# A change to a kernel

A Trainium2 kernel in raw Bass. Each change is traced through the code before it is run; then its result is given, and at the end why.

## The inputs

From the reference program:

~~~python
D_MODEL = 1024
BATCH = 1
SEQ = 512
DEPTH = 2
GRID_W = 64
CTX_LEN = 256
EPS = 1e-6
LN_EPS = 64e-5
MIX_W = D_MODEL
CHUNK = 128
A_GROUPS = 4
A_WIDTH = MIX_W // 2
A_GDIM = A_WIDTH // A_GROUPS
B_HEAD = 64
B_WIDTH = MIX_W // 2
B_HEADS = B_WIDTH // B_HEAD
DECAY_LORA = 64
AAA_LORA = 64
GATE_LORA = 128
C_WIDTH = MIX_W
C_HEADS = 4
C_HEAD = C_WIDTH // C_HEADS
QKV_BLOCK = 4
C_CHUNK = 128
D_FF = 2816
N_EVEN = (DEPTH + 1) // 2
N_ODD = DEPTH // 2
AB_IN = 2 * A_WIDTH + 3 * B_WIDTH + 2 * DECAY_LORA + 2 * AAA_LORA + GATE_LORA
C_IN = 2 * C_WIDTH + 4 * C_HEADS
_first_inputs = first_inputs
_narrow_inputs = first_inputs
DN_HEADS = 4
DN_DK = 128
DN_DV = 128
DN_QK = DN_HEADS * DN_DK
DN_V = DN_HEADS * DN_DV
DN_CONV = 5
CHUNK_2 = 64
N_DIR = 2
CF_WIDTH = 512
CF_CONV = 31
N_BRANCH = 2
D_IN = sum(SIZES)
_drawn_inputs = setup_inputs
def setup_inputs(seed=0):
    out = dict(first_inputs(seed))
    for name, value in second_inputs(seed + 1).items():
        if name != "x":
            out[name + "_2"] = value
    return out
def setup_inputs(seed=0):
    import zlib
    import numpy as np
    out = dict(_drawn_inputs(seed))
    spreads = {}
    factors = {'dn_norm_w_2': 3.445,
     'cf_conv_b_2': 8.0,
     'cf_ln_w_2': 5.789,
     'cf_ln_b_2': 8.0,
     'gate_b_2': 8.0}
    for name, (base, spread) in spreads.items():
        noise = np.random.default_rng([zlib.crc32(name.encode()), seed]).standard_normal(out[name].shape)
        drawn = base * np.exp(spread * noise) if base else spread * noise
        out[name] = __import__('jax').numpy.asarray(drawn.astype(out[name].dtype))
    for name, factor in factors.items():
        out[name] = (out[name] * factor).astype(out[name].dtype)
    return out
~~~

## The kernel

This version passes the check below. Parts that the changes do not touch are left out, as marked.

~~~python
from contextlib import ExitStack, contextmanager
import math
import concourse.bass as bass
from concourse import mybir
F32 = mybir.dt.float32
F32R = mybir.dt.float32r
U32 = mybir.dt.uint32
ALU = mybir.AluOpType
ACT = mybir.ActivationFunctionType
AX = mybir.AxisListType.X
P = 128
D = 1024
# ... lines 13 to 39 left out
    before = [s < t, s > t]
# ... lines 41 to 44 left out
    for lv in range(5):
# ... lines 46 to 66 left out
        for lv in range(5):
# ... lines 68 to 82 left out
        self.sem = sem
# ... lines 84 to 86 left out
        if who.turn is None or self not in who.per:
# ... lines 88 to 97 left out
    def wait_ge(self, sig, n=1):
        self.e.wait_ge(sig.sem, sig.due(self, n))
# ... lines 100 to 117 left out
def build(nc, A, out, ctx):
    SIGNALS.clear()
    V, S, G, M = nc.vector, nc.scalar, nc.gpsimd, nc.tensor
    def signal(name):
        q = Signal(ctx.enter_context(nc.semaphore(name)))
        q.label = name
        SIGNALS.append(q)
        return q
    def sb(name, n):
        return ctx.enter_context(nc.sbuf_tensor(name, [P, n], F32))
    def parts_at(name, n, before=0):
# ... lines 129 to 163 left out
    arena = sb("arena", ARENA)
# ... lines 165 to 189 left out
    scaled = signal("scaled_ready")
    moved = signal("inputs_moved")
    dve_step = signal("dve_step")
# ... lines 193 to 208 left out
    def link(e, step, ins):
        ins.then_inc(step.sem, 1)
        e.wait_ge(step)
# ... lines 212 to 217 left out
    def weights_sp(sp, w, n, start=0):
        def one(src, slot):
            sp.wait_ge(item_done)
            sp.e.dma_start(ring[slot][:, :], src).then_inc(landed[slot].sem, 16)
# ... lines 222 to 315 left out
    def rms_act(act, src, scratch, n, segs, rt, added=False, between=None):
        lo, hi = segs[0][0], segs[-1][0] + segs[-1][1]
        for k in range(n):
            if added:
                act.wait_ge(to_act)
            S.activation(scratch(k)[:, lo:hi], src(k)[:, lo:hi], ACT.Square).then_inc(sq_ready.sem, 1)
# ... lines 322 to 332 left out
    def rms_dve(dve, segs, rt, scale, eps=EPS):
        dve.wait_ge(sum_ready)
        for seg in segs:
            ins = V.tensor_scalar(rt[:, seg[0]:seg[0] + seg[1]], psum[4 + (seg[0] == 0)][:, 0:seg[1]], scale, eps,
# ... lines 337 to 351 left out
    def prenorm_dve(dve, segs, rt, weight=None):
        rms_dve(dve, segs, rt, 1.0 / D)
        lo, hi = segs[0][0], segs[-1][0] + segs[-1][1]
        for k in range(KD):
            if weight is None:
                V.tensor_tensor(hT[:, k, lo:hi], xT[:, k, lo:hi], rt[:, lo:hi], ALU.mult).then_inc(scaled.sem, 1)
# ... lines 358 to 360 left out
    def prenorm_act(act, segs, which):
        for k in range(KD):
            act.wait_ge(scaled)
            for seg in segs:
                t = hT[:, k, seg[0]:seg[0] + seg[1]]
                ins = S.activation(t, t, ACT.Identity, bias=mod_col(which + 1, k, seg), scale=mod_col(which, k, seg))
# ... lines 367 to 423 left out
    def ada_keep(act, n):
        act.wait_ge(ada_used, 4 * (ADA_SETS[n][1] - ADA_SETS[n][0]))
        S.activation(ada_rows(n), ADA_BANK[n], ACT.Identity).then_inc(ada_kept.sem, 1)
# ... lines 427 to 516 left out
    def mixer_ab_in_act(act):
# ... lines 518 to 535 left out
        tiles_act(act, 1, plain(lambda i: lora[:, 1, :], ACT.Identity))
        tiles_act(act, 1, plain(lambda i: lora[:, 2, :], ACT.Sigmoid))
        for i in range(12):
# ... lines 539 to 541 left out
            for seg in BOTH:
                ins = S.activation(raw_seg(i % 2, seg, 1), bank_of(act.tiles % 2, seg), ACT.Identity)
# ... lines 544 to 630 left out
    NCH = T // RC
# ... lines 632 to 663 left out
    def lora_act(act):
        for pair in range(6):
            act.wait_ge(values_turned)
            slot, at = pair // 2, 512 * (pair % 2)
            ins = S.activation(ring[slot][:, at:at + 512], psum[6 + pair % 2], ACT.Identity)
            if pair < 4:
                ins.then_inc(room_pe.sem, 1)
        for kind, d, j in LORA:
            act.wait_ge(prod_act)
            for seg in BOTH:
                src, a, b = bank_of(act.tiles % 2, seg), seg[0], seg[0] + seg[1]
                if kind == 2:
                    ins = S.activation(gT[:, j, a:b], src, ACT.Identity)
                elif kind == 0:
                    ins = S.activation(GT[d][:, j, a:b], src, ACT.Sigmoid, bias=cols("b_w0", 4 * d + j))
                else:
                    ins = S.activation(bT[d][:, j, a:b], src, ACT.Sigmoid, bias=cols("b_a0", 4 * d + j))
# ... lines 681 to 730 left out
    x_ready, nt_ready, xt_last = signal("inverse_ready"), signal("couplings_ready"), signal("turned_inverse_last")
# ... lines 732 to 753 left out
    def rwkv_pe(pe):
        def grams(i, s):
            if i:
                pe.wait_ge(xt_last)
# ... lines 758 to 904 left out
        pe.wait_ge(xt_last, 2)
# ... lines 906 to 911 left out
    def rwkv_act(act):
        def exps(i):
            for d in range(2):
# ... lines 915 to 917 left out
                S.activation(EM[d][:, :, 1 - d:65 - d], g, ACT.Exp, scale=-RDECAY)
                S.activation(PM[:, d], g, ACT.Exp, scale=RDECAY).then_inc(exps_ready.sem, 1)
        def keep_turned(i, s):
            act.wait_ge(turned)
            S.activation(XT[i % 2][:, 2 * s:2 * s + 2], psum[4][:, 256 * s:256 * s + 256]
                         .rearrange("p (j d t) -> p j d t", j=2, d=2), ACT.Identity).then_inc(xt_ready.sem, 1)
        def keep_half(s):
            act.wait_ge(p_done)
            S.activation(PS[:, s].rearrange("p d j t -> p d (j t)"), pair(s, 0, P), ACT.Identity)\
                .then_inc(p_ready.sem, 1)
        def keep_five(done, ready, d):
            act.wait_ge(done)
            S.activation(RS[:, d], four(psum[5], 256 * d), ACT.Identity).then_inc(ready.sem, 1)
        def keep_tokens(i, which):
            act.wait_ge(tok_done)
            for d in range(2):
                ins = S.activation((kdT, bT)[which][d][:, :, chunk_at(d, i)], four(TOKENS[which], 256 * d),
                                   ACT.Identity)
# ... lines 936 to 956 left out
    def rwkv_dve(dve):
# ... lines 958 to 999 left out
        def last_update(i, s):
            dve.wait_ge(dx_done)
            V.copy_predicated(XT[i % 2][:, 2 * s:2 * s + 2].rearrange("p j d t -> p j (d t)"),
                              last_mask.unsqueeze(1).to_broadcast([P, 2, P]),
                              psum[2 * s][:, 256:512].rearrange("p (j c) -> p j c", j=2)).then_inc(xt_last.sem, 1)
# ... lines 1005 to 1015 left out
        for i in range(NCH):
            more = i + 1 < NCH
# ... lines 1018 to 1025 left out
            if more:
# ... lines 1027 to 1030 left out
            if more:
# ... lines 1032 to 1037 left out
            if more:
                prepare_keys(i + 1, 1)
            next_update(1, 4)
            if more:
# ... lines 1042 to 1065 left out
    def rwkv_out_act(act):
        act.wait_ge(ms_ready)
        S.activation(ystat[:, 48:96], ystat[:, 48:96], ACT.Sqrt).then_inc(root_ready.sem, 1)
        for j in range(4):
            act.wait_ge(prod_act)
            for seg in BOTH:
                ins = S.activation(GT[1][:, j, seg[0]:seg[0] + seg[1]], bank_of(j % 2, seg), ACT.Identity,
                                   bias=cols("b_ln_b", j), scale=cols("b_ln_g", j))
# ... lines 1074 to 1098 left out
    def keep(dst, segs, func=ACT.Identity):
# ... lines 1100 to 1137 left out
    def ffn_act(act, layer, segs):
        lo, hi = segs[0][0], segs[-1][0] + segs[-1][1]
        with act.repeat(KF // 2, {item_done: 4, conv_ready: 2, pair_free: 2}) as t:
            for q in range(2):
# ... lines 1142 to 1144 left out
                for seg in segs:
                    if seg[0]:
                        ins = S.activation(grid_at(q, 1, 1), bank_of(par, seg).rearrange("p (r c) -> p r c", c=COLS),
                                           ACT.Identity)
                    else:
                        ins = S.activation(line[q][:, 1:1 + CTX], bank_of(par, seg), ACT.Identity)
                ins.then_inc(tile_read.sem, 1)
                act.wait_ge(item_done)
                for seg in segs:
                    ins = S.activation(bside[q][:, seg[0]:seg[0] + seg[1]], bank_of(1 - par, seg), ACT.Identity)
# ... lines 1155 to 1220 left out
    def split_high_act(act, item, high):
        slot = item % SLOTS
        act.wait_ge(landed[slot], 16)
        S.activation(high[slot], ring[slot][:, :], ACT.Identity).then_inc(w_high_ready.sem, 1)
# ... lines 1225 to 1229 left out
    def latent_up_act(act, first):
# ... lines 1231 to 1234 left out
        for t in range(KF):
# ... lines 1236 to 1241 left out
            S.activation(grid_at(q, 1, 1), a, ACT.Identity)
            S.activation(grid_room(q), a, ACT.Identity, scale=cols("ffn_conv", KF * 13 + t)).then_inc(a_read.sem, 1)
# ... lines 1244 to 1278 left out
    NL = LAT // MC
# ... lines 1280 to 1300 left out
    RA, RB, RX, RW, RK = (rows.take(T) for _ in range(5))
# ... lines 1302 to 1307 left out
    def mlstm_load_sp(sp):
        for dst, src in ((mmask[:, 0:4 * P], A["delta_masks"][:, 0:4 * P]), (diag4, A["delta_masks"][:, NDC:NDC + P]),
                         (gcols, A["gate_cols"]), (bdw.rearrange("p a n o -> p (a n o)"), A["qkv_blocks"])):
            sp.e.dma_start(dst, src).then_inc(extra_in.sem, 16)
# ... lines 1312 to 1315 left out
    def mlstm_in_act(act):
        def evict(i, p):
            for seg in BOTH:
                ins = S.activation(xmT[:, i, seg[0]:seg[0] + seg[1]], bank_of(p, seg), ACT.Identity)
# ... lines 1320 to 1326 left out
        def gates(i, p):
            for seg in BOTH:
                a, b = seg[0], seg[0] + seg[1]
                S.activation(RA[0:64, a:b], bank_of(p, seg)[0:64], ACT.Identity, bias=gcols[0:64, 0:1])
                ins = S.activation(RX[64:128, a:b], bank_of(p, seg)[64:128], ACT.Identity, bias=gcols[64:128, 0:1])
            return ins
        tiles_act(act, 1, gates)
    def shift3_dve(dve, src, dst, w, segs, step):
        for seg in segs:
            a, b = seg[0], seg[0] + seg[1]
            ins = V.tensor_scalar(dst[:, a:b], src[:, a:b], w(1), None, ALU.mult)
        link(dve, step, ins)
        for seg in segs:
            a, b = seg[0], seg[0] + seg[1]
            ins = V.scalar_tensor_tensor(dst[:, a + 1:b], src[:, a:b - 1], w(0), dst[:, a + 1:b], ALU.mult, ALU.add)
        link(dve, step, ins)
        for seg in segs:
            a, b = seg[0], seg[0] + seg[1]
            ins = V.scalar_tensor_tensor(dst[:, a:b - 1], src[:, a + 1:b], w(2), dst[:, a:b - 1], ALU.mult, ALU.add)
# ... lines 1346 to 1352 left out
    def mlstm_mid_pe(pe):
        for n in range(KD):
            pe.wait_ge(made)
            w = bdm[n % 2]
            for src, m in ((xmT, 2), (xcT, 1)):
                pe.wait_ge(tile_read)
                for c in range(NC6):
                    p = pe.tiles % 2
                    dst = psum[2 * p + 1][:, P * c:P * c + P] if c < 2 else psum[2 * p][:, P * (c - 2):P * (c - 1)]
                    ins = M.matmul(dst, src[:, n, P * c:P * c + P], w[:, P * m:P * m + P], start=True, stop=True)
# ... lines 1363 to 1382 left out
    def mlstm_mid_act(act):
# ... lines 1384 to 1386 left out
        S.activation(RW[r, :], RW[r, :], ACT.Exp, scale=-1.0).then_inc(to_dve.sem, 1)
        act.wait_ge(to_act)
        S.activation(RW[r, :], RW[r, :], ACT.Ln).then_inc(to_dve.sem, 1)
        for n in range(KD):
            for what, scale in (("v", 1.0), ("k", C_SCALE)):
                act.wait_ge(prod_act)
                p, dst = act.tiles % 2, vtk if what == "v" else ktk
                S.activation(dst[:, 0:2, P * n:P * n + P], psum[2 * p + 1][:, 0:256].rearrange("p (c f) -> p c f", c=2),
                             ACT.Identity, scale=scale)
                S.activation(dst[:, 2:6, P * n:P * n + P], psum[2 * p][:, :].rearrange("p (c f) -> p c f", c=4),
                             ACT.Identity, scale=scale).then_inc(tile_read.sem, 1)
# ... lines 1398 to 1400 left out
            S.activation(qstage(n), psum[2 * p][:, :], ACT.Identity)
            S.activation(kqT[:, n, :], psum[2 * p + 1][:, :], ACT.Identity, scale=C_SCALE).then_inc(tile_read.sem, 1)
            act.tiles += 1
        act.wait_ge(to_act)
        S.activation(RW[r, :], RW[r, :], ACT.Exp, scale=-1.0)
        S.activation(RX[r, :], RX[r, :], ACT.Exp, scale=-1.0)
        S.activation(mrow[r, 12:18], mrow[r, 12:18], ACT.Exp, scale=-1.0)
# ... lines 1408 to 1411 left out
    def mlstm_mid_dve(dve):
# ... lines 1413 to 1441 left out
        for i in range(NC6):
            for d, q in enumerate((slice(0, 32), slice(32, 64))):
                c = mchunk(d, i)
                src, dst = RA[q, P * c:P * c + P], RK[q, P * c:P * c + P]
                if d:
                    src, dst = src[:, ::-1], dst[:, ::-1]
                end = P * c + (0 if d else P - 1)
                link(dve, dve_step, V.tensor_tensor_scan(dst, RM[q, 0:P], src, mrow[q, c:c + 1], ALU.mult, ALU.max))
# ... lines 1450 to 1515 left out
    def mlstm_scan_act(act):
        def first(u):
# ... lines 1518 to 1521 left out
            S.activation(kwb[u % 2], ktk[:, c, 256 * h:256 * h + 256], ACT.Identity, scale=ctk[:, c, 3, d, h:h + 1])\
                .then_inc(made_act.sem, 1)
            if c >= 2:
                act.wait_ge(to_act)
                S.activation(eb[u % 2], tb[u % 2], ACT.Exp, bias=ctk[:, c, 0, d, h:h + 1], scale=-1.0)\
                    .then_inc(to_dve.sem, 1)
        def second(u):
            i, d, h = UNITS[u]
            c = mchunk(d, i)
            if c >= 2:
                act.wait_ge(prod_read)
                S.activation(t1b[u % 2], psum[4 * (u % 2) + 1][:, 256:512], ACT.Identity,
                             scale=ctk[:, c, 1, d, h:h + 1]).then_inc(to_dve.sem, 1)
# ... lines 1535 to 1593 left out
    def mlstm_out_act(act):
        for n in range(KD):
            S.activation(xcT[:, n, CTX:T], xcT[:, n, CTX:T], ACT.Identity, scale=cols("c_skip", n))\
# ... lines 1597 to 1619 left out
    ktok, vtok2, oacc = (droom.take(NL * 512).rearrange("p (c h v) -> p c h v", c=NL, h=4) for _ in range(3))
# ... lines 1621 to 1628 left out
    gl, beta, gx, Gc, Gt, eG, kdc, dl = (cols4() for _ in range(8))
# ... lines 1630 to 1639 left out
    RHd, STd, KDC, DM, XTd, AT0, AT1, LT0, LT1, QD0, QD1 = ([f4() for _ in range(2)] for _ in range(11))
    AT, LT, QD = ([[a[d], b[d]] for d in range(2)] for a, b in ((AT0, AT1), (LT0, LT1), (QD0, QD1)))
    PMd, X64 = ([sroomd.take(256).rearrange("p (h t) -> p h t", h=4) for _ in range(2)] for _ in range(2))
    Xd, XTs = ([sroomd.take(128).rearrange("p (h t) -> p h t", h=4) for _ in range(2)] for _ in range(2))
    nbeta = flat(wab)[:, 0:32].rearrange("p (c m) -> p c m", c=NL)
# ... lines 1645 to 1669 left out
    def delta_load_sp(sp, l):
        if l == 0:
            sp.e.dma_start(dmask, A["delta_masks"][:, 0:NDC]).then_inc(extra_in.sem, 16)
        for dst, src in ((wab, A[f"ab_cols{l}"]), (alog, A[f"decay_rows{l}"].partition_broadcast(P))):
            sp.e.dma_start(dst, src).then_inc(extra_in.sem, 16)
    assert aroom.at <= HH_D and HH_D + 2 * L8 <= ARENA and WH_FFN + 4 * D <= ARENA
    def delta_split_act(act, ready, high):
        for k in range(KD):
            if ready:
                act.wait_ge(to_act)
            S.activation(high[:, k, :], hT[:, k, CTX:T], ACT.Identity).then_inc(to_dve.sem, 1)
# ... lines 1681 to 1768 left out
    def delta_in_act(act, l):
        first = block_starts["delta", l]
        split_high_act(act, first + 1, wh_d)
        def decays():
# ... lines 1773 to 1776 left out
            link(act, act_step, S.activation(gl, gl, ACT.Exp, scale=-1.0))
            S.activation(gl, gl, ACT.Ln, bias=ones[:, 0:1]).then_inc(gl_act.sem, 1)
        def keep_turned(n):
            act.wait_ge(turn_done)
            dst = (vtok2 if n < 4 else ktok)[:, :, n % 4, :]
            S.activation(dst, TURN_BANK[n % 2].rearrange("p (c v) -> p c v", c=NL), ACT.Identity)\
                .then_inc(turn_read.sem, 1)
        for i in range(24):
# ... lines 1785 to 1791 left out
            elif m is None:
                S.activation(fraw[i % 2][:, 2:2 + LAT], bank, ACT.Identity)
                ins = S.activation(qkvT[:, j, :], bank, ACT.Identity, scale=cols("qkv_conv", 12 * (5 * l + 2) + j))
            elif i % 2:
                ins = S.activation(cpad[m][:, 15:15 + LAT], bank, ACT.Identity)
# ... lines 1797 to 1802 left out
            if i == 0:
                act.wait_ge(ab_summed)
                S.activation(sqb[1], psum[6][:, :], ACT.Identity).then_inc(ab_kept.sem, 1)
# ... lines 1806 to 1818 left out
            if i == 7:
                act.wait_ge(cum_ready)
                S.activation(eG, Gc, ACT.Exp)
                S.activation(kdc, kdc, ACT.Exp)
                link(act, act_step, S.activation(dl, Gt, ACT.Exp))
            if i == 14:
                act.wait_ge(ms_ready)
                S.activation(roots, roots, ACT.Sqrt).then_inc(root_ready.sem, 1)
            if i - 1 in TURN_AFTER:
                for n in range(2):
                    keep_turned(TURN_AFTER[i - 1] + n)
        sq_used.skip(act, 2)
        val_used.skip(act, 2)
    def delta_prenorm_dve(dve, l):
        rms_dve(dve, LATENT, drt, 1.0 / D)
        for k in range(KD + 1):
            if k < KD:
                V.scalar_tensor_tensor(hT[:, k, CTX:T], xT[:, k, CTX:T], cols("norm_w", 8 * l + k), drt[:, CTX:T],
                                       ALU.mult, ALU.mult).then_inc(to_act.sem, 1)
            if k:
                dve.wait_ge(to_dve)
                V.tensor_tensor(hl_d[:, k - 1, :], hT[:, k - 1, CTX:T], hh_d[:, k - 1, :].bitcast(F32), ALU.subtract)                    .then_inc(h_ready.sem, 1)
    def delta_in_dve(dve, l):
        first = block_starts["delta", l]
        split_low_dve(dve, first + 1, wh_d)
        for q in range(2):
            V.memset(fraw[q][:, 0:2], 0.0)
            V.memset(fraw[q][:, LAT + 2:LAT + 4], 0.0)
        for q in range(4):
            V.memset(cpad[q][:, 0:15], 0.0)
            ins = V.memset(cpad[q][:, LAT + 15:LAT + 30], 0.0)
        link(dve, dve_step, ins)
        for i in range(24):
            if i + 2 < 24:
                split_low_dve(dve, first + i + 2, wh_d)
            dve.wait_ge(tile_read)
            m, j = conv_input(i), i - 2
            if m is None and i < 20:
                y = qkvT[:, j, :]
                for n, tap in enumerate((0, 1, 3, 4)):
                    ins = V.scalar_tensor_tensor(y, fraw[i % 2][:, tap:tap + LAT], cols("qkv_conv", 12 * (5 * l + tap) + j),
                                                 y, ALU.mult, ALU.add)
                    if n < 3:
                        link(dve, dve_step, ins)
                ins.then_inc(taps_ready.sem, 1)
            elif i < 20 and i % 2:
                t = cpad[m][:, 15:15 + LAT]
                link(dve, val_used, V.tensor_tensor(t, t, sgb[m % 2], ALU.mult))
            if i == 1:
                loaded(dve, 12 + 2 * l)
                dve.wait_ge(ab_done)
                V.tensor_tensor(gx, psum[4][:, 0:64].rearrange("p (c a m) -> p c a m", c=NL, a=2)[:, :, 0, :],
                                alog[:, 8:16].unsqueeze(1).to_broadcast([P, NL, 8]), ALU.add).then_inc(gx_ready.sem, 1)
            if i == 3:
                dve.wait_ge(gl_act)
                link(dve, dve_step, V.scalar_tensor_tensor(gl, gx, 0.0, gl, ALU.max, ALU.add))
                V.scalar_tensor_tensor(gl, gl, -1.0, alog[:, 0:8].unsqueeze(1).to_broadcast([P, NL, 8]),
                                       ALU.mult, ALU.mult).then_inc(gl_ready.sem, 1)
            if i == 6:
                dve.wait_ge(cum_done)
                by_chunk = lambda t: t.rearrange("p c (d h) -> p d c h", d=2)
                V.tensor_copy(by_chunk(Gc), psum[6][:, 0:32].rearrange("p (d c h) -> p d c h", d=2, c=NL))
                link(dve, dve_step, V.tensor_copy(by_chunk(Gt), psum[6][:, 32:64].rearrange("p (d c h) -> p d c h", d=2, c=NL)))
                V.tensor_scalar(gx, Gc, -1.0, None, ALU.mult)
                V.tensor_tensor(kdc, Gt, Gc, ALU.subtract).then_inc(cum_ready.sem, 1)
            if i == 13:
                dve.wait_ge(sq_used, 8)
                V.tensor_scalar(roots[:, 0:16], psum[7][:, 0:16], float(P), P * EPS, ALU.mult, ALU.add)
                V.tensor_scalar(roots[:, 16:32], psum[7][:, 16:32], 1.0, EPS, ALU.mult, ALU.add).then_inc(ms_ready.sem, 1)
            if i == 14:
                dve.wait_ge(root_ready)
                V.reciprocal(roots, roots).then_inc(roots_back.sem, 1)
            if 16 <= i < 20:
                for n in range(2 * (i - 16), 2 * (i - 16) + 2):
                    dve.wait_ge(rt_done)
                    t = qkvT[:, HEADS[n], :]
                    V.tensor_tensor(t, t, ROOTS_BANK[n % 2], ALU.mult).then_inc(rt_read.sem, 1)
            conv_taps(dve, l, sum(CONV_AT[0:i]), CONV_AT[i])
    def head_mm(dst, lhs, rhs, start=True, stop=True):
        for h in range(4):
            ins = M.matmul(dst[:, P * h:P * h + P], lhs(h), rhs(h), start=start, stop=stop)
        return ins
    g_done, kk_done, kq_done, ks_done = (signal(f"delta_{n}_done") for n in ("decay", "kk", "kq", "ks"))
    dm_ready, dm_masked, dm_exp = signal("decay_rows_ready"), signal("decay_rows_masked"), signal("decay_matrix_ready")
    kb_ready, lt_ready = signal("scaled_keys_ready"), signal("delta_couplings_ready")
# ... lines 1904 to 1910 stand in the diff
    heads = lambda b: b.rearrange("p (h t) -> p h t", h=4)
    B32 = [slice(32 * b, 32 * b + 32) for b in range(4)]
    def dchunk(d, i):
        return i if d == 0 else NL - 1 - i
    def dcols(d, i):
        return slice(P * dchunk(d, i), P * dchunk(d, i) + P)
    def block_pairs(d):
        return ((0, 1), (2, 3)) if d == 0 else ((1, 0), (3, 2))
    def block_halves(d):
        return (HALF[0], HALF[1]) if d == 0 else (HALF[1], HALF[0])
    def corner(d, at, n=32):
        return DB[d][0][:, at:at + 4 * n].rearrange("p (h t) -> p h t", h=4)
    def delta_scan_pe(pe):
        def decay(i, d):
            c = dchunk(d, i)
            if i:
                pe.wait_ge(at_read)
            head_mm(DB[d][1], lambda h: gl[:, c, 4 * d + h:4 * d + h + 1].to_broadcast([P, P]), lambda h: incl_d[d])\
                .then_inc(g_done.sem, 1)
        def keys(i, d):
            pe.wait_ge(dm_masked)
            k = lambda h: qkvT[:, 4 + h, dcols(d, i)]
            head_mm(DB[d][1], k, k).then_inc(kk_done.sem, 1)
        def queries(i, d):
            pe.wait_ge(kb_ready)
            at = dcols(d, i)
            head_mm(DB[d][1], lambda h: qkvT[:, 4 + h, at], lambda h: qkvT[:, h, at]).then_inc(kq_done.sem, 1)
        def old_state(i, d):
            pe.wait_ge(delta_through)
            head_mm(DB[d][3], lambda h: qkvT[:, 4 + h, dcols(d, i)], lambda h: STd[d][:, h, :]).then_inc(ks_done.sem, 1)
        def first(i, d):
            pe.wait_ge(lt_ready)
            if i:
                pe.wait_ge(xt_last)
            for h in range(4):
                for b in B32:
                    ins = M.matmul(corner(d, 256)[b, h, :], LT[d][i % 2][b, h, b], eye32[b, :], start=True, stop=True)
            ins.then_inc(level_done.sem, 1)
        def half(i, d):
            pe.wait_ge(x_ready)
            for h in range(4):
                for b in B32:
                    ins = M.matmul(corner(d, 0)[b, h, :], LT[d][i % 2][b, h, b], Xd[d][b, h, :], start=True, stop=True)
            ins.then_inc(pm_done.sem, 1)
        def level(d):
            pe.wait_ge(pm_ready)
            for h in range(4):
                for b in B32:
                    ins = M.matmul(corner(d, 256)[b, h, :], XTs[d][b, h, :], PMd[d][b, h, 0:32], start=True, stop=True)
            ins.then_inc(level_done.sem, 1)
        def half_pairs(i, d):
            pe.wait_ge(x_ready)
            for h in range(4):
                for lo, hi in block_pairs(d):
                    ins = M.matmul(corner(d, 0)[B32[hi], h, :], LT[d][i % 2][B32[lo], h, B32[hi]], Xd[d][B32[lo], h, :],
                                   start=True, stop=True)
            ins.then_inc(pm_done.sem, 1)
        def level_pairs(d):
            pe.wait_ge(pm_ready)
            for h in range(4):
                for lo, hi in block_pairs(d):
                    x, m = XTs[d][B32[hi], h, :], PMd[d][B32[hi], h, 0:32]
                    M.matmul(corner(d, 256)[B32[hi], h, :], x, m, start=True, stop=True)
                    ins = M.matmul(corner(d, 384)[B32[lo], h, :], m, x, start=True, stop=True)
            ins.then_inc(level_done.sem, 1)
        def half_halves(i, d):
            lo, hi = block_halves(d)
            pe.wait_ge(x64_ready)
            for h in range(4):
                ins = M.matmul(corner(d, 0, 64)[hi, h, :], LT[d][i % 2][lo, h, hi], X64[d][lo, h, :], start=True, stop=True)
            ins.then_inc(pm_done.sem, 1)
        def level_halves(d):
            lo, hi = block_halves(d)
            pe.wait_ge(pm_ready)
            for h in range(4):
                ins = M.matmul(corner(d, 256, 64)[lo, h, :], PMd[d][hi, h, :], XTd[d][hi, h, hi], start=True, stop=True)
            ins.then_inc(level_done.sem, 1)
        def solve(i, d):
            pe.wait_ge(rh_ready)
            head_mm(DB[d][3], lambda h: XTd[d][:, h, :], lambda h: RHd[d][:, h, :]).then_inc(solve_done.sem, 1)
        def outputs(i, d):
            pe.wait_ge(rs_ready)
            pe.wait_ge(kdc_ready)
            for h in range(4):
                hs = slice(P * h, P * h + P)
                M.matmul(DB[d][3][:, hs], QD[d][i % 2][:, h, :], STd[d][:, h, :], start=True, stop=False)
                M.matmul(DB[d][3][:, hs], AT[d][i % 2][:, h, :], RHd[d][:, h, :], start=False, stop=True)
            head_mm(DB[d][2], lambda h: KDC[d][:, h, :], lambda h: RHd[d][:, h, :]).then_inc(d_out_done.sem, 1)
        for d in range(2):
            decay(0, d)
        for d in range(2):
            keys(0, d)
        for d in range(2):
            queries(0, d)
        for i in range(NL):
            more = i + 1 < NL
            for d in range(2):
                first(i, d)
            if i:
                for d in range(2):
                    solve(i - 1, d)
            for lv in range(1, 5):
                for d in range(2):
                    half(i, d)
                if lv == 1:
                    if i:
                        outputs(i - 1, 0)
                    if more:
                        decay(i + 1, 0)
                if lv == 2:
                    if i:
                        outputs(i - 1, 1)
                    if more:
                        decay(i + 1, 1)
# ... lines 2025 to 2040 stand in the diff
                half_halves(i, d)
            for d in range(2):
                level_halves(d)
        pe.wait_ge(xt_last, 2)
        for d in range(2):
            solve(NL - 1, d)
        for d in range(2):
            outputs(NL - 1, d)
# ... lines 2049 to 2058 stand in the diff
            act.wait_ge(g_done)
            S.activation(QD[d][i % 2], heads(DB[d][1]), ACT.Exp).then_inc(dm_ready.sem, 1)
        def decay_matrix(i, d):
            c = dchunk(d, i)
            act.wait_ge(dm_masked)
# ... lines 2064 to 2080 stand in the diff
        def keep_half_halves(d):
            hi = block_halves(d)[1]
            act.wait_ge(pm_done)
            S.activation(PMd[d][hi, :, :], corner(d, 0, 64)[hi], ACT.Identity).then_inc(pm_ready.sem, 1)
        def join_blocks(d):
            act.wait_ge(x_four)
            for b in range(4):
                if b // 2 == block_halves(d)[0].start // 64:
                    S.activation(X64[d][B32[b], :, 32 * (b % 2):32 * (b % 2) + 32], Xd[d][B32[b]], ACT.Identity)
                ins = S.activation(XTd[d][B32[b], :, B32[b]], XTs[d][B32[b]], ACT.Identity)
            ins.then_inc(x_joined.sem, 1)
        for d in range(2):
            clear(d)
# ... lines 2094 to 2101 stand in the diff
            for lv in range(1, 5):
                for d in range(2):
                    keep_half(d)
                if lv == 1 and more:
# ... lines 2106 to 2114 stand in the diff
                        decay_matrix(i + 1, 1)
            for d in range(2):
                keep_half(d)
            for d in range(2):
                join_blocks(d)
            for d in range(2):
                keep_half_halves(d)
# ... lines 2122 to 2130 stand in the diff
        link(dve, dve_step, V.tensor_scalar(nbeta, beta, -1.0, None, ALU.mult))
        for d in range(2):
            V.memset(STd[d], 0.0).then_inc(delta_through.sem, 1)
        def decay_mask(d):
# ... lines 2135 to 2142 stand in the diff
            V.tensor_tensor(AT[d][i % 2], heads(DB[d][1]), DM[d], ALU.mult).then_inc(at_read.sem, 1)
            V.tensor_tensor(QD[d][i % 2], QD[d][i % 2], qkvT[:, 0:4, dcols(d, i)], ALU.mult)
        def update(d, lv):
            dve.wait_ge(level_done)
            if lv == 0:
                dve.wait_ge(x_clear)
            link(dve, dve_step, V.copy_predicated(Xd[d], lev_d[d][lv].bitcast(U32).unsqueeze(1).to_broadcast([P, 4, 32]),
                                                  corner(d, 256)))
            V.transpose(XTs[d].rearrange("p h t -> p (h t)"), Xd[d].rearrange("p h t -> p (h t)")).then_inc(x_ready.sem, 1)
            if lv == 4:
                V.engine_nop().then_inc(x_four.sem, 1)
        def update_pairs(d):
            dve.wait_ge(level_done)
            dve.wait_ge(x_joined)
            for lo, hi in block_pairs(d):
                if lo // 2 == block_halves(d)[0].start // 64:
                    V.tensor_copy(X64[d][B32[hi], :, 32 * (lo % 2):32 * (lo % 2) + 32], corner(d, 256)[B32[hi]])
                ins = V.tensor_copy(XTd[d][B32[lo], :, B32[hi]], corner(d, 384)[B32[lo]])
            ins.then_inc(x64_ready.sem, 1)
        def update_halves(d):
            lo, hi = block_halves(d)
# ... lines 2164 to 2170 stand in the diff
            V.tensor_tensor(RHd[d], heads(DB[d][3]), every(beta, dchunk(d, i), d), ALU.mult).then_inc(rs_ready.sem, 1)
        def take_state(i, d):
            c = dchunk(d, i)
            dve.wait_ge(d_out_done)
            link(dve, dve_step, V.tensor_tensor(STd[d], STd[d], every(dl, c, d), ALU.mult))
            V.tensor_tensor(STd[d], STd[d], heads(DB[d][2]), ALU.add)
            if c in came:
                ins = V.tensor_tensor(oacc[:, c], oacc[:, c], heads(DB[d][3]), ALU.add)
            else:
                came.add(c)
                ins = V.tensor_copy(oacc[:, c], heads(DB[d][3]))
# ... lines 2182 to 2187 stand in the diff
            scores(0, d)
        for d in range(2):
            V.memset(XTd[d], 0.0)
            V.memset(X64[d], 0.0)
        for i in range(NL):
            more = i + 1 < NL
            for d in range(2):
                update(d, 0)
            if i:
                for d in range(2):
                    solved(i - 1, d)
            for lv in range(1, 5):
                for d in range(2):
                    update(d, lv)
                if lv == 1:
                    if i:
                        take_state(i - 1, 0)
                    if more:
                        decay_mask(0)
                if lv == 2:
                    if i:
# ... lines 2209 to 2214 stand in the diff
                for d in range(2):
                    couplings(i + 1, d)
                for d in range(2):
                    scores(i + 1, d)
            for d in range(2):
                update_halves(d)
            for d in range(2):
                right_side(i, d)
        for d in range(2):
            solved(NL - 1, d)
        for d in range(2):
            take_state(NL - 1, d)
    def branch_pe(pe, l):
        block_starts["branch", l] = pe.items
        def turn_rows():
            pe.wait_ge(o_scaled)
            for h in range(4):
                for c in range(NL):
                    ins = M.matmul(psum[3 + h][:, P * c:P * c + P], oacc[:, c, h, :], ident, start=True, stop=True)
                ins.then_inc(o_turned.sem, 1)
        def sums(bank, t):
            for j in range(4):
                ins = M.matmul(bank[:, :], ones, t[:, j], start=(j == 0), stop=(j == 3))
            return ins
        for i in range(20):
            split_product_pe(pe, 1, wh_b, part(hh_b, CTX), part(hlT), LATENT, lead=None if i else h_ready)
            if i == 5:
                turn_rows()
            if i == CC + 2:
                pe.wait_ge(cc_ready)
                sums(psum[1], ccT).then_inc(cc_summed.sem, 1)
            if i == CC + 5:
                pe.wait_ge(cc_sq)
                sums(psum[7], cfsq).then_inc(cc_sq_summed.sem, 1)
    CC = (124 - CONV_IN + CONV_POST - 1) // CONV_POST
    def branch_act(act, l):
        first = block_starts["branch", l]
        blocks_from(act, first)
        split_high_act(act, first, wh_b)
        delta_split_act(act, False, hh_b)
        split_high_act(act, first + 1, wh_b)
        for i in range(20):
            if i + 2 < 20:
                split_high_act(act, first + i + 2, wh_b)
            act.wait_ge(item_done)
            bank = bank_of(act.tiles % 2, LATENT[0])
            if i < 4:
                ins = S.activation(zbT[:, i, :], bank, ACT.Silu)
            else:
                ins = S.activation(gatesT[:, i - 4, :], bank, ACT.Sigmoid, bias=cols("gate_b", 16 * l + i - 4))
            ins.then_inc(tile_read.sem, 1)
            act.tiles += 1
            if i == 2:
                act.wait_ge(ms_ready)
                S.activation(dstat, dstat, ACT.Sqrt).then_inc(root_ready.sem, 1)
            if i == CC + 4:
                act.wait_ge(cc_centered)
                S.activation(cfsq.rearrange("p i (a t) -> p i a t", a=2), ccT, ACT.Square).then_inc(cc_sq.sem, 1)
            if i == CC + 7:
                act.wait_ge(ms_ready)
                S.activation(drt[:, 0:LAT], drt[:, 0:LAT], ACT.Sqrt).then_inc(root_ready.sem, 1)
            if i == CC + 9:
                act.wait_ge(cc_scaled)
                for j in range(4):
                    S.activation(ccT[:, j], ccT[:, j], ACT.Silu, bias=cols("cf_ln_b", 4 * l + j),
                                 scale=cols("cf_ln_w", 4 * l + j)).then_inc(cc_silu.sem, 1)
    def branch_dve(dve, l):
        first = block_starts["branch", l]
        mean = drt[:, 0:LAT]
        spread = halves2(mean).unsqueeze(1).to_broadcast([P, 4, 2, CTX])
        o = oacc.rearrange("p c h v -> p (c h) v")
        split_low_dve(dve, first, wh_b)
        for k in range(KD):
            dve.wait_ge(to_dve)
            V.tensor_tensor(hlT[:, k, CTX:T], hT[:, k, CTX:T], hh_b[:, k, :].bitcast(F32), ALU.subtract)\
                .then_inc(h_ready.sem, 1)
        split_low_dve(dve, first + 1, wh_b)
        for i in range(20):
            if i + 2 < 20:
                split_low_dve(dve, first + i + 2, wh_b)
# ... lines 2295 to 2335 left out
    def join_pe(pe):
# ... lines 2337 to 2340 left out
        for n in range(KD):
# ... lines 2342 to 2345 left out
            for b, src in enumerate((zaT, ccT)):
                for k in range(4):
                    ins = M.matmul(psum[2 * (n % 2) + b][:, :], ring[slot][:, P * (4 * b + k):P * (4 * b + k) + P],
                                   src[:, k], start=(k == 0), stop=(k == 3))
# ... lines 2350 to 2720 left out
~~~

## The check

Each version is built for the chip and then run in the instruction-level simulator with its race detector on. The run must end, and the outputs must be finite and agree with the reference within bounds. A version can fail by a data race, a semaphore race, a deadlock, NaN or inf, wrong values, a read of memory that it has not written, or a refusal by the build. The simulator fills memory that was never written with NaN and refuses most reads of bytes that still belong to an earlier tile.

## Change 1, to the kernel above

~~~diff
--- before.py
+++ after.py
@@ -1904,7 +1904,7 @@
     x_clear, x_ready, x_four = signal("x_cleared"), signal("x_level_ready"), signal("x_blocks_ready")
     pm_done, pm_ready, level_done = signal("delta_pm_done"), signal("delta_pm_ready"), signal("delta_level_done")
     x64_ready, x_joined, x64_made = signal("x64_ready"), signal("x_blocks_joined"), signal("x64_made")
-    xt_last, rh_act = signal("xt_last_level"), signal("old_state_scaled")
+    xt_last = signal("xt_last_level")
     at_read, rh_ready, solve_done, rs_ready = (signal(f"delta_{n}") for n in ("at_read", "rh_ready", "solve_done", "rs_ready"))
     d_out_done, kdc_ready = signal("delta_out_done"), signal("decayed_keys_ready")
     DB = [[psum[4 * d + i] for i in range(4)] for d in range(2)]
@@ -2025,16 +2025,17 @@
                         keys(i + 1, 0)
                 if lv == 3 and more:
                     keys(i + 1, 1)
-                    queries(i + 1, 0)
                 if lv == 4:
                     if more:
-                        queries(i + 1, 1)
+                        queries(i + 1, 0)
                     old_state(i, 0)
                 for d in range(2):
                     level(d)
             for d in range(2):
                 half_pairs(i, d)
             old_state(i, 1)
+            if more:
+                queries(i + 1, 1)
             for d in range(2):
                 level_pairs(d)
             for d in range(2):
@@ -2049,10 +2050,6 @@
         delta_through.skip(pe, 2)
         at_read.skip(pe, 2)
     def delta_scan_act(act):
-        def scaled(out, src, scale):
-            for h in range(4):
-                ins = S.activation(out[:, h, :], src[:, h, :], ACT.Identity, scale=scale(h))
-            return ins
         def clear(d):
             S.activation(Xd[d], eye32.unsqueeze(1).to_broadcast([P, 4, 32]), ACT.Identity).then_inc(x_clear.sem, 1)
         def decay_rows(i, d):
@@ -2064,17 +2061,6 @@
             for h in range(4):
                 ins = S.activation(DM[d][:, h, :], DM[d][:, h, :], ACT.Exp, bias=gx[:, c, 4 * d + h:4 * d + h + 1])
             ins.then_inc(dm_exp.sem, 1)
-        def scaled_keys(i, d):
-            c = dchunk(d, i)
-            act.wait_ge(kk_done)
-            scaled(LT[d][i % 2], heads(DB[d][1]), lambda h: nbeta[:, c, 4 * d + h:4 * d + h + 1]).then_inc(kb_ready.sem, 1)
-        def decayed_keys(i, d):
-            c = dchunk(d, i)
-            scaled(KDC[d], ktok[:, c], lambda h: kdc[:, c, 4 * d + h:4 * d + h + 1]).then_inc(kdc_ready.sem, 1)
-        def old_state(i, d):
-            c = dchunk(d, i)
-            act.wait_ge(ks_done)
-            scaled(RHd[d], heads(DB[d][3]), lambda h: eG[:, c, 4 * d + h:4 * d + h + 1]).then_inc(rh_act.sem, 1)
         def keep_half(d):
             act.wait_ge(pm_done)
             S.activation(PMd[d][:, :, 0:32], corner(d, 0), ACT.Identity).then_inc(pm_ready.sem, 1)
@@ -2094,8 +2080,6 @@
         for d in range(2):
             decay_rows(0, d)
         for d in range(2):
-            scaled_keys(0, d)
-        for d in range(2):
             decay_matrix(0, d)
         for i in range(NL):
             more = i + 1 < NL
@@ -2106,9 +2090,7 @@
                     decay_rows(i + 1, 0)
                 if lv == 2 and more:
                     decay_rows(i + 1, 1)
-                    scaled_keys(i + 1, 0)
                 if lv == 3 and more:
-                    scaled_keys(i + 1, 1)
                     decay_matrix(i + 1, 0)
                 if lv == 4:
                     if more:
@@ -2122,9 +2104,6 @@
             for d in range(2):
                 if more:
                     clear(d)
-                old_state(i, d)
-            for d in range(2):
-                decayed_keys(i, d)
     def delta_scan_dve(dve):
         every = lambda t, c, d: t[:, c, 4 * d:4 * d + 4].unsqueeze(2).to_broadcast([P, 4, P])
         came = set()
@@ -2135,8 +2114,15 @@
             dve.wait_ge(dm_ready)
             V.tensor_tensor(DM[d], heads(DB[d][1]), neg_d[d].unsqueeze(1).to_broadcast([P, 4, P]), ALU.add)\
                 .then_inc(dm_masked.sem, 1)
+        def scaled_keys(i, d):
+            dve.wait_ge(kk_done)
+            V.tensor_tensor(LT[d][i % 2], heads(DB[d][1]), every(nbeta, dchunk(d, i), d), ALU.mult).then_inc(kb_ready.sem, 1)
+        def decayed_keys(i, d):
+            c = dchunk(d, i)
+            V.tensor_tensor(KDC[d], ktok[:, c], every(kdc, c, d), ALU.mult).then_inc(kdc_ready.sem, 1)
         def couplings(i, d):
             dve.wait_ge(dm_exp)
+            dve.wait_ge(kb_ready)
             V.tensor_tensor(LT[d][i % 2], LT[d][i % 2], DM[d], ALU.mult).then_inc(lt_ready.sem, 1)
         def scores(i, d):
             dve.wait_ge(kq_done)
@@ -2164,7 +2150,8 @@
             dve.wait_ge(level_done)
             V.tensor_copy(XTd[d][lo, :, hi], corner(d, 256, 64)[lo]).then_inc(xt_last.sem, 1)
         def right_side(i, d):
-            dve.wait_ge(rh_act)
+            dve.wait_ge(ks_done)
+            link(dve, dve_step, V.tensor_tensor(RHd[d], heads(DB[d][3]), every(eG, dchunk(d, i), d), ALU.mult))
             V.tensor_tensor(RHd[d], vtok2[:, dchunk(d, i)], RHd[d], ALU.subtract).then_inc(rh_ready.sem, 1)
         def solved(i, d):
             dve.wait_ge(solve_done)
@@ -2182,6 +2169,8 @@
             ins.then_inc(delta_through.sem, 1)
         for d in range(2):
             decay_mask(d)
+        for d in range(2):
+            scaled_keys(0, d)
         for d in range(2):
             couplings(0, d)
         for d in range(2):
@@ -2209,6 +2198,14 @@
                         take_state(i - 1, 1)
                     if more:
                         decay_mask(1)
+                if lv == 3:
+                    if more:
+                        scaled_keys(i + 1, 0)
+                    decayed_keys(i, 0)
+                if lv == 4:
+                    if more:
+                        scaled_keys(i + 1, 1)
+                    decayed_keys(i, 1)
             for d in range(2):
                 update_pairs(d)
             if more:
~~~

### Trace

1. The hunks in order.
- Signals: `rh_act` goes; `xt_last` stays.
- PE: `queries(i+1,0)` moves from lv 3 to lv 4, and `queries(i+1,1)` from lv 4 to after `old_state(i,1)`. Bank `DB[d][1]`; semaphores `kb_ready`, `kq_done`.
- ACT: `scaled`, `scaled_keys`, `decayed_keys` and `old_state` go with their calls, and with them the waits on `kk_done` and `ks_done`.
- DVE: new `scaled_keys` (PSUM `DB[d][1]`, `nbeta`, into `LT`), `decayed_keys` (`ktok`, `kdc`, into `KDC`), a `kb_ready` wait in `couplings`, and `right_side` now reads `DB[d][3]` and `eG`.
- DVE calls: `scaled_keys(0,d)` before the loop; at lv 3 `scaled_keys(i+1,0)` and `decayed_keys(i,0)`; at lv 4 the same for d = 1.

2. Names. Do any uses of removed helpers stay? Remaining ACT calls are `clear`, `decay_rows`, `decay_matrix`, `keep_half`, `join_blocks`, `keep_half_halves`. `rh_act` was waited only in the old `right_side`. Nothing printed is left dangling.

3. Prologue. PE: decay 0,1; keys 0,1 wait `dm_masked` 1,2; queries 0,1 wait `kb_ready` 1,2. ACT: clears, `decay_rows` on `g_done` 1,2, `decay_matrix` on `dm_masked` 1,2. DVE: `decay_mask` twice on `dm_ready`, `scaled_keys(0,d)` on `kk_done` 1,2, `couplings` on `dm_exp` and `kb_ready` 1,2, `scores` on `kq_done`. Each wait names something that needs only earlier items. No cycle.

4. Bank `DB[d][1]` through the loop. Chain: decay (PE) → exp (ACT) `dm_ready` → mask (DVE) `dm_masked` → keys (PE) `kk_done` → `scaled_keys` (DVE) `kb_ready` → queries (PE) `kq_done` → `scores` (DVE) `at_read` → next decay. Every handover has a semaphore attached to the reading or writing instruction, so no two engines sit in the bank together. `decay_matrix` touches only `DM` and `gx`, not PSUM.

5. Deadlock, trip i = 1 with more true.
- PE lv 2 `keys(2,0)` needs DVE's `decay_mask(0)` at lv 1; that sits after `update(d,1)` and `take_state(0,0)`, fed by PE's lv 1 levels and `outputs(0,0)`. Both precede.
- PE lv 3 `keys(2,1)` needs `decay_mask(1)` at DVE lv 2, fed by lv 2 levels. Precedes.
- DVE lv 3 `scaled_keys(2,0)` needs `kk_done` from PE lv 2.
- PE lv 4 `queries(2,0)` needs that, and DVE reaches it after `update(d,3)`, fed by PE lv 3 levels.
- DVE lv 4 `scaled_keys(2,1)` needs `keys(2,1)`, PE lv 3.
- PE `queries(2,1)` after `half_pairs` needs DVE lv 4, fed by PE lv 4 levels. `level_pairs` comes later, but DVE asks for it only in `update_pairs`, after `scaled_keys(2,1)`.
With queries left at lv 3, PE would have waited on a DVE step behind lv 3's own levels; the move avoids that. At i = NL-1 the `more` calls vanish on all engines and only `decayed_keys(3,d)` stays, which waits on nothing. No cycle.

6. Counts with NL = 4. `kb_ready`: 8 increments, 8 PE waits, 8 DVE waits, both in order d = 0, 1. `kk_done` and `ks_done`: 8 PE increments, 8 DVE waits. `kdc_ready`: 8 DVE increments in order (i,0),(i,1); PE's `outputs` waits 8 times in the same order. `delta_through`: 2 + 8 against 8 waits and `skip(pe, 2)`, unchanged. Each of these signals has one incrementing engine per phase, so a wait cannot be met by another's increment.

7. `LT`. Does `couplings` read `LT` stale from the same engine? The Trainium skill, VectorE page, says the DRAIN does not make a same-engine read-after-write safe; the added `dve.wait_ge(kb_ready)` supplies the semaphore. For reuse, `scaled_keys(i+1,d)` writes slot (i+1)%2, last read by PE in trip i-1's `half_halves`. `kk_done` for i+1 comes from a later PE matmul, and matmuls complete in program order. Closed.

8. `KDC`. `decayed_keys(i,0)` runs at lv 3, earlier than before. Last reader is `outputs(i-1,0)`, whose `d_out_done` DVE waited for in `take_state(i-1,0)` at lv 1; for d = 1, `take_state(i-1,1)` at lv 2 precedes lv 4. PE's `outputs(i,d)` waits `kdc_ready`. Closed in both directions.

9. New DVE operands. Who wrote `kdc`, `eG` and `ktok`, and is DVE ordered behind them? ACT writes eG and kdc at i == 7, followed by `link(act, act_step, ... dl ...)`, and ktok in `keep_turned`. ACT is a strict FIFO, and DVE has waited `dm_ready` from a later ACT instruction before any of these reads. `nbeta` is DVE's own, with a `link` after it.

10. `right_side`. `ks_done` covers PE's write to `DB[d][3]`. RHd's former readers (`outputs(i-1,d)`) are covered by `d_out_done`. The first multiply is linked, so the subtract in the next line sees it. `solve` overwrites `DB[d][3]` only after `rh_ready`, raised by the subtract, which follows the linked read. Closed.

11. Removed ACT waits: does ACT now run ahead over something? `clear(d)` overwrites `Xd`: PE's reads in `half_pairs` precede the `half_halves` whose `pm_done` `keep_half_halves` waits for; DVE's reads precede `x_four`. `decay_rows(i+1,d)` rewrites QD slot (i-1)%2 after `g_done`, and PE issues `outputs(i-1,d)` before that decay. `PMd` is protected by `pm_done` as PE passes its levels.
After the last trip ACT comes to `branch_act`, where `delta_split_act(act, False, hh_b)` has no wait of its own; what runs between the two is left out. If `hh_b` or `wh_b` covered ktok or qkvT, the order would still hold: `decayed_keys(3,1)` precedes `update_pairs`, whose `x64_ready` gates `half_halves`, whose `pm_done` ACT takes; `old_state(3,1)` also precedes it on PE. `eG` is read later, in `right_side(3,d)`. The placement of `hh_b` and `wh_b` is left out, so an overlap there is not shown.

12. Legality. `scaled_keys` and `right_side` take one PSUM input and one SBUF broadcast, within the limit of one PSUM tensor input for VectorE. `decayed_keys` has two SBUF inputs, all starting at partition 0. `every(...)` gives [P,4,P], matching `heads(...)`, `ktok[:, c]` and the outputs. Arithmetic is unchanged: the same per-partition factors, with nbeta carrying the sign; the subtraction keeps its order.

13. Weighing. No step found a fault. The riskiest new access is DVE's in-place `LT` product in `couplings` after its own `scaled_keys`, closed by `dve.wait_ge(kb_ready)`; next is the wait cycle around `queries`, closed by moving both calls past the DVE points. The residue is the unseen overlay of the branch buffers with `eG`. The forecast is that the version passes.

Verdict before the run: it passes the check (chance of passing: 88 in 100).

### Result

The version passed the check. It also gave the right result on a Trainium2 chip.

## Why change 1 passed

A near version failed with a data race:

~~~text
RaceCondition: Single-core race (core 0)
READ(arena) without proper synchronization with prior op WRITE(arena) which is DVE instruction #2079, but this READ is only synchronized with DVE instructions through #2078.
Prior Instruction I-24306 : DVE TensorTensor wait:S[delta_kk_done]>=1 out=[dt.float32@arena_set+23680:[[34512, 128], [1, 512]]] in=[dt.float32@bank_set+512:[[4096, 128], [1, 512]], dt.float32@arena_set+15200:[[34512, 128], [1, 4], [0, 128]]] op=AluOpType.mult  update:S[scaled_keys_ready]++1
[cut]
~~~

From that version to this one:

~~~diff
--- before.py
+++ after.py
@@ -2123,4 +2123,5 @@
         def couplings(i, d):
             dve.wait_ge(dm_exp)
+            dve.wait_ge(kb_ready)
             V.tensor_tensor(LT[d][i % 2], LT[d][i % 2], DM[d], ALU.mult).then_inc(lt_ready.sem, 1)
         def scores(i, d):
~~~

The change moves the write of `LT[d][i % 2]` from ACT to DVE. Before it, `scaled_keys` and then `decay_matrix` ran on ACT, so `dm_exp`, raised by the later ACT instruction, also told DVE that `LT` was written. After it, `dm_exp` proves only that DVE's `decay_mask` and ACT's exponentials are done. `dve.wait_ge(kb_ready)` in `couplings` waits for the DVE multiply itself.

The near version lacks exactly that line. Its message names DVE instruction #2079 (I-24306), a multiply waiting on `delta_kk_done` >= 1 and raising `scaled_keys_ready`: `scaled_keys(0, 0)`. The reader was ordered only through #2078. The message as cut does not print the reader; it is likely the in-place multiply in `couplings(0, 0)`. The rule comes from the message and the skill's VectorE page: program order on DVE does not make a read after write safe. That page also reports that one intervening DVE op removed the staleness, and `scaled_keys(0, 1)` stands between, so harm on a chip is unclear (not run).

The other risk is a wait cycle. `scaled_keys(i + 1, 0)` now follows DVE's `update(d, 3)`, so `queries(i+1, 0)` ahead of PE's lv 3 levels would have blocked both (not run); the move to lv 4 keeps it open, and `queries(i + 1, 1)` after `half_pairs` does the same for d = 1.

The trace in hindsight. The forecast was right. Step 7 decided it: it names the same-engine read-after-write on `LT` and the `kb_ready` wait, which the near version's message confirms. Step 5 rightly traced the moved `queries`. 

Recounted with four chunks and two directions: 8 increments and 8 waits for `kb_ready` on each of PE and DVE, 8 for `kdc_ready`, and 2 + 8 for `delta_through` against 8 waits and `skip(pe, 2)`.

Step 11 rested on left-out placement of `hh_b` and `wh_b`; the pass settles that the race detector found no unordered overlap with `eG`. Step 7 did not say why the passing kernel needed no such wait: there `dm_exp` came from the engine that wrote `LT`.

To carry over. When a producer moves from ScalarE onto the VectorE queue that consumes it, check whether the consumer's old wait still covers the write, and if it does not, require a wait that covers it, such as one on the producer's own semaphore, or an explicit drain. Also check that any TensorE step waiting on the moved producer comes after the TensorE work which that producer's queue position needs.
